# Differential-attention chunk mask as packed bfloat16 matmul operands, with the constant table laid out anew

A Trainium2 kernel in raw Bass, reviewed for correctness before it was run.

## The reference

~~~python
import math
import jax
import jax.numpy as jnp
from jax import lax
import numpy as np
D_MODEL = 1024
BATCH = 1
SEQ = 512
DEPTH = 1
CHUNK = 64
Q_BLOCK = 128
ROPE_THETA = 10000.0
NORM_EPS = 1e-6
DA_HEADS = 4
DA_QK_DIM = 64
DA_V_DIM = 2 * DA_QK_DIM
DA_WIDTH = DA_HEADS * DA_V_DIM
HG_HEADS = 4
HG_DIM = 128
HG_WIDTH = HG_HEADS * HG_DIM
RW_HEADS = 8
RW_DIM = 64
RW_WIDTH = RW_HEADS * RW_DIM
RW_DECAY_LORA = 64
RW_A_LORA = 64
RW_V_LORA = 32
RW_GATE_LORA = 128
RW_GN_EPS = 64e-5
RW_COLS = (RW_WIDTH, RW_WIDTH, RW_WIDTH, RW_DECAY_LORA, RW_A_LORA, RW_GATE_LORA)
RW_SHIFT_WIDTH = sum(RW_COLS)
RW_SPLIT_IDX = tuple(np.cumsum(RW_COLS)[:-1].tolist())
N_BRANCHES = 3
FFN_HIDDEN = -(-8 * D_MODEL // (3 * 256)) * 256
ADA_WIDTH = 6 * D_MODEL
COL_SIZES = (
    2 * DA_HEADS * DA_QK_DIM, 2 * DA_HEADS * DA_QK_DIM, DA_WIDTH,
    HG_WIDTH, HG_WIDTH, HG_WIDTH, HG_WIDTH,
    RW_SHIFT_WIDTH,
    N_BRANCHES * D_MODEL,
)
IN_COLS = sum(COL_SIZES)
SPLIT_IDX = tuple(np.cumsum(COL_SIZES)[:-1].tolist())
kernel_name = "chunk_causal_hybrid_diffattn_hgrn2_rwkv7"
def rms_norm(x, w, eps=NORM_EPS):
    xf = x.astype(jnp.float32)
    y = xf * lax.rsqrt(jnp.mean(xf * xf, axis=-1, keepdims=True) + eps)
    return (y * w.astype(jnp.float32)).astype(x.dtype)
def rope_tables(positions):
    inv_freq = ROPE_THETA ** (-jnp.arange(0, DA_QK_DIM, 2, dtype=jnp.float32) / DA_QK_DIM)
    ang = positions.astype(jnp.float32)[..., None] * inv_freq
    return jnp.cos(ang), jnp.sin(ang)
def apply_rope(x, cos, sin):
    cos = cos[:, :, None, None, :]
    sin = sin[:, :, None, None, :]
    x1, x2 = jnp.split(x, 2, axis=-1)
    return jnp.concatenate([x1 * cos - x2 * sin, x2 * cos + x1 * sin], axis=-1)
def diff_attention(q, k, v, cos, sin, lam_vecs, subln_w, layer_idx):
    Bn, Sn = q.shape[0], q.shape[1]
    q = apply_rope(q.reshape(Bn, Sn, DA_HEADS, 2, DA_QK_DIM).astype(jnp.float32), cos, sin) * (DA_QK_DIM ** -0.5)
    k = apply_rope(k.reshape(Bn, Sn, DA_HEADS, 2, DA_QK_DIM).astype(jnp.float32), cos, sin)
    v = v.reshape(Bn, Sn, DA_HEADS, DA_V_DIM).astype(jnp.float32)
    lam_init = 0.8 - 0.6 * math.exp(-0.3 * layer_idx)
    lv = lam_vecs.astype(jnp.float32)
    lam = jnp.exp(jnp.sum(lv[0] * lv[1])) - jnp.exp(jnp.sum(lv[2] * lv[3])) + lam_init
    outs = []
    for blk in range(Sn // Q_BLOCK):
        start = blk * Q_BLOCK
        end = start + Q_BLOCK
        s = jnp.einsum('bqhme,bkhme->bhmqk', q[:, start:end], k[:, :end])
        q_chunk = (start + jnp.arange(Q_BLOCK)) // CHUNK
        k_chunk = jnp.arange(end) // CHUNK
        allowed = k_chunk[None, :] <= q_chunk[:, None]
        p = jax.nn.softmax(jnp.where(allowed, s, -jnp.inf), axis=-1)
        pd = p[:, :, 0] - lam * p[:, :, 1]
        outs.append(jnp.einsum('bhqk,bkhd->bqhd', pd, v[:, :end]))
    o = jnp.concatenate(outs, axis=1)
    o = rms_norm(o, subln_w) * (1.0 - lam_init)
    return o.reshape(Bn, Sn, DA_WIDTH)
def hgrn2(f_pre, i_in, q_in, g_in, lb, norm_w):
    Bn, Sn = f_pre.shape[0], f_pre.shape[1]
    nc = Sn // CHUNK
    z = f_pre.astype(jnp.float32)
    lb = lb.astype(jnp.float32)
    log_f = jnp.logaddexp(jnp.log(lb), jnp.log1p(-lb) + jax.nn.log_sigmoid(z))
    key = (1.0 - lb) * jax.nn.sigmoid(-z)
    def to_chunks(t):
        return t.astype(jnp.float32).reshape(Bn, nc, CHUNK, HG_HEADS, HG_DIM).transpose(1, 0, 3, 2, 4)
    causal = jnp.tril(jnp.ones((CHUNK, CHUNK), dtype=bool))
    def chunk_step(state, inp):
        qc, kc, vc, lfc = inp
        b = jnp.cumsum(lfc, axis=2)
        rel = jnp.where(causal[:, :, None], b[:, :, :, None, :] - b[:, :, None, :, :], -jnp.inf)
        scores = jnp.einsum('bhqd,bhkd,bhqkd->bhqk', qc, kc, jnp.exp(rel))
        o_intra = jnp.einsum('bhqk,bhkv->bhqv', scores, vc)
        o_inter = jnp.einsum('bhqd,bhdv->bhqv', qc * jnp.exp(b), state)
        b_last = b[:, :, -1:, :]
        new_state = jnp.exp(b_last)[:, :, 0, :, None] * state + jnp.einsum(
            'bhkd,bhkv->bhdv', kc * jnp.exp(b_last - b), vc)
        return new_state, o_intra + o_inter
    s0 = jnp.zeros((Bn, HG_HEADS, HG_DIM, HG_DIM), jnp.float32)
    _, o = lax.scan(chunk_step, s0, (to_chunks(q_in), to_chunks(key), to_chunks(i_in), to_chunks(log_f)))
    o = o.transpose(1, 0, 3, 2, 4).reshape(Bn, Sn, HG_HEADS, HG_DIM)
    g = jax.nn.silu(g_in.astype(jnp.float32)).reshape(Bn, Sn, HG_HEADS, HG_DIM)
    return (rms_norm(o, norm_w) * g).reshape(Bn, Sn, HG_WIDTH)
def rwkv7(u, mu, w0, w2, a0, a2, g2, k_k, k_a, r_k, gn_w, gn_b, v_first, v_res):
    Bn, Sn = u.shape[0], u.shape[1]
    u = u.astype(jnp.float32)
    u_prev = jnp.pad(u, ((0, 0), (1, 0), (0, 0)))[:, :-1]
    u = u + (u_prev - u) * mu
    r, k, v, w_lo, a_lo, g_lo = jnp.split(u, RW_SPLIT_IDX, axis=-1)
    w = -jax.nn.softplus(-(w0 + jnp.tanh(w_lo) @ w2)) - 0.5
    decay = jnp.exp(-jnp.exp(w))
    a = jax.nn.sigmoid(a0 + a_lo @ a2)
    g = jax.nn.sigmoid(g_lo) @ g2
    if v_res is None:
        v_first = v
    else:
        v0, v1, v2 = v_res
        v = v + (v_first - v) * jax.nn.sigmoid(v0 + (v @ v1) @ v2)
    def heads(t):
        return t.reshape(Bn, Sn, RW_HEADS, RW_DIM)
    kk = heads(k * k_k)
    kk = kk * lax.rsqrt(jnp.maximum(jnp.sum(kk * kk, axis=-1, keepdims=True), 1e-24))
    k = k * (1.0 + (a - 1.0) * k_a)
    r_h, k_h, v_h, w_h, a_h = heads(r), heads(k), heads(v), heads(decay), heads(a)
    def step(state, inp):
        r_t, w_t, k_t, v_t, kk_t, a_t = inp
        sa = jnp.einsum('bhvk,bhk->bhv', state, -kk_t)
        state = (state * w_t[:, :, None, :] + sa[..., None] * (kk_t * a_t)[:, :, None, :]
                 + v_t[..., None] * k_t[:, :, None, :])
        return state, jnp.einsum('bhvk,bhk->bhv', state, r_t)
    s0 = jnp.zeros((Bn, RW_HEADS, RW_DIM, RW_DIM), jnp.float32)
    xs = tuple(t.transpose(1, 0, 2, 3) for t in (r_h, w_h, k_h, v_h, kk, a_h))
    _, o = lax.scan(step, s0, xs)
    o = o.transpose(1, 0, 2, 3)
    mean = jnp.mean(o, axis=-1, keepdims=True)
    var = jnp.mean(jnp.square(o - mean), axis=-1, keepdims=True)
    o = (o - mean) * lax.rsqrt(var + RW_GN_EPS) * gn_w.reshape(RW_HEADS, RW_DIM) + gn_b.reshape(RW_HEADS, RW_DIM)
    o = o + jnp.sum(r_h * k_h * r_k, axis=-1, keepdims=True) * v_h
    return o.reshape(Bn, Sn, RW_WIDTH) * g, v_first
def setup_inputs(seed: int = 0) -> dict:
    key = jax.random.key(seed)
    keys = jax.random.split(key, 40)
    counter = [0]
    def nk():
        counter[0] += 1
        return keys[counter[0] - 1]
    def normal(shape, scale):
        return jax.random.normal(nk(), shape, jnp.float32) * scale
    L, D = DEPTH, D_MODEL
    x = normal((BATCH, SEQ, D), 1.0)
    c = normal((BATCH, D), 1.0)
    offset = jax.random.randint(nk(), (BATCH, 1), 0, 1024, dtype=jnp.int32)
    positions = offset + jnp.arange(SEQ, dtype=jnp.int32)[None, :]
    return {
        "x": x,
        "c": c,
        "positions": positions,
        "ada_w": normal((L, D, ADA_WIDTH), 0.5 * D ** -0.5),
        "ada_b": normal((L, ADA_WIDTH), 0.01),
        "norm_mix_w": 1.0 + normal((L, D), 0.05),
        "norm_ffn_w": 1.0 + normal((L, D), 0.05),
        "w_in": normal((L, D, IN_COLS), D ** -0.5),
        "da_lambda": normal((L, 4, DA_QK_DIM), 0.1),
        "da_subln_w": 1.0 + normal((L, DA_V_DIM), 0.05),
        "hg_lb": normal((L, HG_WIDTH), 0.5),
        "hg_norm_w": 1.0 + normal((L, HG_DIM), 0.05),
        "rw_mu": jax.random.uniform(nk(), (L, RW_SHIFT_WIDTH), jnp.float32, 0.0, 1.0),
        "rw_w0": jax.random.uniform(nk(), (L, RW_WIDTH), jnp.float32, -6.0, -1.0),
        "rw_w2": normal((L, RW_DECAY_LORA, RW_WIDTH), RW_DECAY_LORA ** -0.5),
        "rw_a0": normal((L, RW_WIDTH), 0.1),
        "rw_a2": normal((L, RW_A_LORA, RW_WIDTH), RW_A_LORA ** -0.5),
        "rw_g2": normal((L, RW_GATE_LORA, RW_WIDTH), RW_GATE_LORA ** -0.5),
        "rw_k_k": 0.85 + normal((L, RW_WIDTH), 0.05),
        "rw_k_a": 1.0 + normal((L, RW_WIDTH), 0.05),
        "rw_r_k": normal((L, RW_HEADS, RW_DIM), 0.1),
        "rw_gn_w": 1.0 + normal((L, RW_WIDTH), 0.05),
        "rw_gn_b": normal((L, RW_WIDTH), 0.01),
        "rw_v0": normal((L - 1, RW_WIDTH), 0.1),
        "rw_v1": normal((L - 1, RW_WIDTH, RW_V_LORA), RW_WIDTH ** -0.5),
        "rw_v2": normal((L - 1, RW_V_LORA, RW_WIDTH), RW_V_LORA ** -0.5),
        "w_branch_a": normal((L, DA_WIDTH, D), DA_WIDTH ** -0.5),
        "w_branch_b": normal((L, HG_WIDTH, D), HG_WIDTH ** -0.5),
        "w_branch_c": normal((L, RW_WIDTH, D), RW_WIDTH ** -0.5),
        "w_out": normal((L, D, D), D ** -0.5),
        "ffn_w_in": normal((L, D, 2 * FFN_HIDDEN), D ** -0.5),
        "ffn_w_out": normal((L, FFN_HIDDEN, D), FFN_HIDDEN ** -0.5),
        "final_norm_w": 1.0 + normal((D,), 0.05),
    }
def reference(x, c, positions, ada_w, ada_b, norm_mix_w, norm_ffn_w, w_in, da_lambda, da_subln_w,
              hg_lb, hg_norm_w, rw_mu, rw_w0, rw_w2, rw_a0, rw_a2, rw_g2, rw_k_k, rw_k_a, rw_r_k,
              rw_gn_w, rw_gn_b, rw_v0, rw_v1, rw_v2, w_branch_a, w_branch_b, w_branch_c, w_out,
              ffn_w_in, ffn_w_out, final_norm_w):
    dt = x.dtype
    cos, sin = rope_tables(positions)
    lb_all = jnp.cumsum(jax.nn.softmax(hg_lb.astype(jnp.float32), axis=0), axis=0)
    lb_all = lb_all - lb_all[0]
    c_act = jax.nn.silu(c.astype(jnp.float32))
    v_first = None
    for l in range(DEPTH):
        ada = c_act @ ada_w[l].astype(jnp.float32) + ada_b[l].astype(jnp.float32)
        shift1, scale1, gate1, shift2, scale2, gate2 = [t[:, None, :] for t in jnp.split(ada, 6, axis=-1)]
        h = rms_norm(x, norm_mix_w[l]).astype(jnp.float32) * (1.0 + scale1) + shift1
        u = h.astype(dt) @ w_in[l]
        da_q, da_k, da_v, hg_f, hg_i, hg_q, hg_g, rw_u, gates = jnp.split(u, SPLIT_IDX, axis=-1)
        o_a = diff_attention(da_q, da_k, da_v, cos, sin, da_lambda[l], da_subln_w[l], l)
        o_b = hgrn2(hg_f, hg_i, hg_q, hg_g, lb_all[l], hg_norm_w[l])
        v_res = None if l == 0 else (rw_v0[l - 1], rw_v1[l - 1], rw_v2[l - 1])
        o_c, v_first = rwkv7(rw_u, rw_mu[l], rw_w0[l], rw_w2[l], rw_a0[l], rw_a2[l], rw_g2[l],
                             rw_k_k[l], rw_k_a[l], rw_r_k[l], rw_gn_w[l], rw_gn_b[l], v_first, v_res)
        g_a, g_b, g_c = jnp.split(jax.nn.sigmoid(gates.astype(jnp.float32)), N_BRANCHES, axis=-1)
        merged = g_a * (o_a @ w_branch_a[l]) + g_b * (o_b @ w_branch_b[l]) + g_c * (o_c @ w_branch_c[l])
        mix = merged.astype(dt) @ w_out[l]
        x = x + (gate1 * mix).astype(dt)
        h = rms_norm(x, norm_ffn_w[l]).astype(jnp.float32) * (1.0 + scale2) + shift2
        gate_h, up_h = jnp.split(h.astype(dt) @ ffn_w_in[l], 2, axis=-1)
        ffn = (jax.nn.silu(gate_h) * up_h) @ ffn_w_out[l]
        x = x + (gate2 * ffn).astype(dt)
    return rms_norm(x, final_norm_w)
_drawn_inputs = setup_inputs
def setup_inputs(seed=0):
    import zlib
    import numpy as np
    out = dict(_drawn_inputs(seed))
    spreads = {}
    factors = {'ada_b': 4.685,
     'norm_mix_w': 3.206,
     'norm_ffn_w': 11.448,
     'da_lambda': 5.679,
     'da_subln_w': 49.309,
     'hg_norm_w': 29.911,
     'rw_w2': 7.924,
     'rw_a0': 8.0,
     'rw_k_k': 200.0,
     'rw_k_a': 7.813,
     'rw_gn_w': 64.0,
     'rw_gn_b': 200.0}
    for name, (base, spread) in spreads.items():
        noise = np.random.default_rng([zlib.crc32(name.encode()), seed]).standard_normal(out[name].shape)
        drawn = base * np.exp(spread * noise) if base else spread * noise
        out[name] = jnp.asarray(drawn.astype(out[name].dtype))
    for name, factor in factors.items():
        out[name] = (out[name] * factor).astype(out[name].dtype)
    return out
~~~

## The kernel before

This version passed the check below.

Parts that the change does not touch are left out, as marked.

~~~python
from contextlib import ExitStack
import concourse.bass as bass
from concourse import mybir
F32 = mybir.dt.float32
F32R = mybir.dt.float32r
U8 = mybir.dt.uint8
I32 = mybir.dt.int32
ALU = mybir.AluOpType
ACT = mybir.ActivationFunctionType
AX_X = mybir.AxisListType.X
P = 128
D = 1024
T = 512
KC = D // P
TB = T // P
FFN = 2816
EPS = 1e-6
GN_EPS = 64e-5
DECAY = 0.6065306597126334
LAM_INIT = 0.2
TWO_PI = 6.283185307179586
TURN = (6.28125, 0.0019350051879882812, 3.0198680e-07)
ROUND = 12582912.0
LEVELS = 7
RW_LEVELS = 6
PAIRS = T // P
DA_Q, DA_K, DA_V, HG_F, HG_I, HG_Q, HG_G, RW_U, GATES = 0, 512, 1024, 1536, 2048, 2560, 3072, 3584, 5376
V_MU, V_W0, V_A0, V_KK, V_KA, V_RK, V_GNW, V_GNB, V_HGN, V_SUB, V_NM, V_NF, V_C, V_ADAB = (
    0, 14, 18, 22, 26, 30, 34, 38, 42, 43, 44, 52, 60, 68)
NVEC = 116
C_ID, C_ONES, C_FREQ, C_EPS, C_GEPS, C_HPI, N_FIRST = 0, 128, 256, 257, 258, 259, 260
C_BLK, C_MASK, C_MA, C_MB, C_ID64, C_SEL, C_SELT = 260, 388, 644, 772, 900, 964, 996
NCONST = C_SELT + 512
EARLY = [
    [("rw lora", 4), ("rw kk", 4)] + [(("rw kn", x_), 4) for x_ in range(2)]
    + [(("rw sums", n, x_), 4) for n in range(3) for x_ in range(2)]
    + [("rw pro", 4)] + [((what, i), 1) for i in range(1, 4) for what in ("rw first", "rw lev")] + [(("rw lev", 4), 2)]
    + [((what, c), n) for c in range(PAIRS - 1) for what, n in (("rw lo", 2), ("rw mid", 1), ("rw gap", 1), ("rw hi", 2))]
    + [(("rw fin", k), n) for k, n in enumerate((1, 1, 4, 2, 2))]
    + [("rw mean", 4), ("rw bv", 2), ("rw var", 2), ("rw g", 8), ("rw past", 8), ("rw end", 0)],
    [(("hg z", 0), 4), (("hg z", 1), 4)] + [(("hg sc", lev), 2) for lev in range(1, LEVELS + 1)]
    + [("hg past", 4), ("hg left", 2)] + [(("hg tok", c), 2) for c in range(TB)] + [("hg ss", 4), ("hg end", 0)],
    [(("da", t), 4 if t % 8 in (2, 5) else 2) for t in range(4 * TB)] + [(("da", 4 * TB + 1), 4), (("da", 4 * TB + 2), 4)]
    + [("da end", 0)],
]
E_Z, E_HQ, E_HG, E_QK, E_RW, N_EARLY = 0, 4, 8, 12, 32, 52
def e_gates(j):
    return 20 + 6 * j + (8 if j >= 2 else 0)
def early_parts():
    parts = []
    for u in range(N_EARLY):
        if E_RW <= u < E_RW + 8:
            parts += [(u // 2, u, 2 * x_, "rw", x_ == 0, x_ == 1) for x_ in range(2)]
        else:
            parts += [(u // 2, u, 2 * x_, "h", x_ == 0, x_ == 3) for x_ in range(4)]
    return parts
def stretch(place):
    total = 0
    for number, places in enumerate(EARLY):
        end = total + sum(n for _, n in places)
        for name, n in places:
            if name == place:
                return number, total, end
            total += n
    raise KeyError(place)
def panels_before(part):
    parts = early_parts()
    return parts[part][0] if part < len(parts) else N_EARLY // 2
ADA = (0, 4, 1, 5, 2, 6, 3, 7) + tuple(range(12, 20)) + tuple(range(8, 12)) + tuple(range(20, 24))
FFN_LATE = 3
COND = 6
LATE_WITH = (0, 0, 2, 2, 2, 2, 2)
RAW = 3
RING = 2
LOG_AND_EXP = 6
DOWN = 6
BANKS = 8
def panel_stream(w_in, ada_w, wbr, w_out, f_in, f_out):
    def stationary(w, col, kc=KC):
        return w.rearrange("(k p) n -> p k n", p=P)[:, 0:kc, col:col + 256]
    def moving(w, half, col):
        return w.rearrange("(k p) n -> p k n", p=P)[:, 4 * half:4 * half + 4, col:col + 512]
    first = [("first", stationary(ada_w, 256 * n)) for n in ADA[:8]]
    late = [("ada", stationary(ada_w, 256 * n)) for n in ADA[8:]]
    rw = [("w", stationary(w_in, RW_U + 256 * n)) for n in range(7)]
    out = first[:2] + rw[:1] + first[2:4] + rw[1:2] + first[4:]
# ... lines 87 to 266 left out
    b.rotate(8)
    for j in range(4):
        for g in range(2):
            for m in range(2):
                b.add("branch", j, g, m)
    for n in range(2):
        for tb in range(TB):
            b.add("out", n, tb)
    for kc in range(KC):
        b.add("h", 1, 0, kc, bank=kc % 7)
    for m in range(2):
        b.add("ffn", 0, 0, m, bank=1 + m)
    for kc in range(KC):
        b.add("h", 1, 1, kc, bank=(3, 4, 5, 6, 7, 0, 3, 4)[kc])
    for j in range(FFN // 256):
        for which in range(2):
            for m in range(2):
                if j or which:
                    b.add("ffn", j, which, m)
            if which == 0 and j >= FFN_LATE:
                late_ada()
    for tb in range(TB):
        for n in range(2):
            b.add("down", tb, n)
    assert not late
    return b
def panel_ends():
    ends = [("bank", ("rw", 2 * n + 1)) for n in range(7)]
    early = [("bank", ("early", 2 * q + 1)) for q in range(N_EARLY // 2)]
    at_hg, at_da = (panels_before(stretch(place)[1]) for place in ("rw end", "hg end"))
    ends += early[:at_hg] + [("panel used", 1), ("bank", ("hg v", TB - 1))]
    ends += early[at_hg:at_da] + [("panel used", 2), ("bank", ("da v", TB - 1))]
    ends += early[at_da:]
    ends += [("bank", ("branch", j, g, 1)) for j in range(4) for g in range(2)]
    ends += [("panel used", 3), ("bank", ("out", 0, TB - 1))] + 2 * [("bank", ("out", 1, TB - 1))]
    for j in range(FFN // 256):
        ends += [("bank", ("ffn", j, which, 1)) for which in range(2)]
    ends += [("down k", 2 * j + 2) for j in range(FFN // 256)]
    return ends
def build(nc, x, ada_w, w_in, wba, wbb, wbc, w_out, f_in, f_out, w2, a2, g2,
          vecs, consts, levels, gate_b, final_w, lam, positions, out):
    panels = panel_stream(w_in, ada_w, (wba, wbb, wbc), w_out, f_in, f_out)
    plan = bank_plan()
    with ExitStack() as ctx:
        def sb(name, shape, dt=F32):
            return ctx.enter_context(nc.sbuf_tensor(name, shape, dt))
        raw = sb("raw", [P, RAW, 2048])
        raw_low = nc.alloc_sbuf_tensor_at("raw_low", [P, RAW, 2048], F32R, offset=nc.sbuf_base - RAW * 2048 * 4)
        whi = sb("whi", [P, RING, 2048], F32R)
        wlo = sb("wlo", [P, RING, 2048], F32R)
        h_place = [nc.sbuf_base]
        hhi = sb("hhi", [P, KC, T], F32R)
        h_place.append(nc.sbuf_base)
        hlo = sb("hlo", [P, KC, T], F32R)
        cst = sb("cst", [P, NCONST])
        lev64 = sb("lev64", [P, 2 * RW_LEVELS + 1, 64], U8)
        vrow = sb("vrow", [NVEC, P])
        vc = sb("vc", [P, NVEC])
        ca = sb("ca", [P, KC])
        small = sb("small", [P, 160])
        ada_cols = sb("ada_cols", [P, 48])
        gmul = sb("gmul", [P, 2, KC])
        gate_row = sb("gate_row", [P, 2, D])
        ada_acc = sb("ada_acc", [P, 2, 2, 256])
        stage = gate_row[:, 1, :].rearrange("p (s t) -> p s t", s=2)
        early_out = nc.dram_tensor("early_out", (N_EARLY, P, T), F32, kind="Internal").ap()
        base = -(-nc.sbuf_base // 64) * 64
        size = (nc.sbuf_usable_end - base) // 64 * 64 - 64
        sb("arena_fence", [P, size // 4 - 16])
        def at(name, kb, shape, dt=F32):
            n = 2 if dt == U8 else 4
            for extent in shape[1:]:
                n *= extent
            assert kb * 1024 + n <= size, (name, kb + n / 1024, size / 1024)
            return nc.alloc_sbuf_tensor_at(name, shape, dt, offset=base + int(kb * 1024))
        x_in = at("x_in", 0, [P, TB, D])
        x_norm = at("x_norm", 16, [P, TB, D])
        h_tmp = at("h_tmp", 32, [P, 2, T])
        ca_wide = at("ca_wide", 44, [P, KC, 32])
        cond = [at(f"cond{n}", 48 + 8 * n, [P, KC, 256]) for n in range(COND)]
        third_hi = at("third_hi", 80, [P, 2048], F32R)
        third_lo = at("third_lo", 88, [P, 2048], F32R)
        lev_f32 = at("lev_f32", 40, [P, 2 * RW_LEVELS + 1, 64])
        oc_hi = at("oc_hi", 0, [P, 4, T], F32R)
        oc_lo = at("oc_lo", 8, [P, 4, T], F32R)
        R = at("R", 16, [P, 4, T])
        K = at("K", 24, [P, 4, T])
        V = at("V", 32, [P, 4, T])
        A = at("A", 40, [P, 4, T])
        B = at("B", 48, [P, 4, T])
        gate_lo = at("gate_lo", 56, [P, T])
        norms = at("norms", 58, [8, T])
        norm_hi = at("norm_hi", 66, [8, T], F32R)
        norm_lo = at("norm_lo", 68, [8, T], F32R)
        bonus_hi = at("bonus_hi", 58, [8, T], F32R)
        bonus_lo = at("bonus_lo", 60, [8, T], F32R)
        select = at("select", 97, [8, T], F32R)
        lora_w = at("lora_w", 60, [P, 2, T])
        lora_in = at("lora_in", 64, [P, T])
        u_prev = at("u_prev", 66, [P, 2, T + 1])
        decay = at("decay", 72, [P, 4, T])
        shifted = at("shifted", 80, [P, 32, 65])
        cum = at("cum", 88.125, [P, 4, T])
        squares = at("squares", 0, [P, 4, T])
        kfac = at("kfac", 8, [P, 4, T])
        restart = at("restart", 8, [P, T])
        AR = at("AR", 0, [P, 4, 8, 2, 64])
        BK = at("BK", 72, [P, 4, 8, 2, 64])
        X = at("X", 16, [P, 8, 64])
        LX = at("LX", 18, [P, 8, 64])
        XT = [at("XT0", 20, [P, 8, 64]), at("XT1", 22, [P, 8, 64])]
        UV = [[at(f"UV{p}{ab}", 24 + 4 * p + 2 * ab, [P, T]) for ab in range(2)] for p in range(2)]
        SC = [[at(f"SC{p}{ab}", 40 + 8 * p + 4 * ab, [P, 8, P]) for ab in range(2)] for p in range(2)]
        KBtok = [at(f"KBtok{ab}", 88.25 + 2 * ab, [P, T]) for ab in range(2)]
        rhs_u = at("rhs_u", 92.25, [P, 2, 256])
        M = at("M", 94.25, [P, 4, 64])
# ... lines 383 to 386 left out
        Z = at("Z", 40, [P, 4, T])
# ... lines 388 to 394 left out
        ST = at("ST", 80, [P, TB, 4, P])
        U = at("U", 80, [P, 4, T])
# ... lines 397 to 414 left out
        sg = [at("sg0", 0, [P, 3, 2, T])[:, :, :, :], at("sg1", 48, [P, 3, 2, T])[:, :, :, :]]
        sg += [nc.alloc_sbuf_tensor_at(f"sg{2 + n}", [P, 3, 2, T], F32, offset=place)[:, :, :, :] for n, place in enumerate(h_place)]
        br = [at("br0", 12, [P, 2, T])[:, :, :], at("br1", 72, [P, 2, T])[:, :, :]]
        br += [nc.alloc_sbuf_tensor_at(f"br{2 + n}", [P, 2, T], F32, offset=place + 12 * 1024)[:, :, :]
               for n, place in enumerate(h_place)]
        mg_hi = at("mg_hi", 60, [P, KC, T], F32R)
# ... lines 421 to 434 left out
        psum = [ctx.enter_context(nc.psum_tensor(f"bank{b}", [P, T], F32)) for b in range(BANKS)]
        bank_full = [ctx.enter_context(nc.semaphore(f"bank{b}_full")) for b in range(BANKS)]
        bank_free = [ctx.enter_context(nc.semaphore(f"bank{b}_free")) for b in range(BANKS)]
        raw_loaded = [ctx.enter_context(nc.semaphore(f"raw{s}_loaded")) for s in range(RAW)]
        def sem(name):
            return ctx.enter_context(nc.semaphore(name))
# ... lines 441 to 604 left out
        def blocks(tile):
            return tile[:, :, :].rearrange("p a (b t) -> p (a b) t", t=P)
        ident = cst[:, C_ID:C_ID + P]
        ones = cst[:, C_ONES:C_ONES + P]
        pair_ones = cst[:, C_BLK:C_BLK + P]
        SS_HALF = 92
        SS, RSTD, OM_MU, OM_KA, BLAST, HLAST, MX, RS, LR, NLAM, SUBW, NB, SUM, FAC = (
# ... lines 612 to 616 left out
        HALF = (slice(0, 64), slice(64, 128))
        def chunks(tile):
            return tile[:, :, :].rearrange("p a (c t) -> p (a c) t", t=64)
        O = AR[:, :, :, :, :].rearrange("p a c w t -> p (a c) w t")[:, :, 0, :]
# ... lines 621 to 628 left out
        def _(sp):
            sp.dma_start(vrow[:, :], vecs).then_inc(s_vectors_in, 16)
            sp.dma_start(cst[:, 0:N_FIRST], consts[:, 0:N_FIRST]).then_inc(s_constants_in, 16)
            for tb in range(TB):
                sp.dma_start(x_in[:, tb, :], x[tb * P:tb * P + P, :]).then_inc(s_x_in[tb], 16)
# ... lines 634 to 655 left out
        def _(pool):
            pool.wait_ge(*full("row", 7))
            pool.dma_start(cst[:, N_FIRST:NCONST], consts[:, N_FIRST:NCONST]).then_inc(s_constants_late, 16)
            pool.dma_start(lev_f32[:, :, :], levels.rearrange("p (l c) -> p l c", c=64)).then_inc(s_masks_in, 16)
            def gate_bias(g):
# ... lines 661 to 669 left out
            pool.wait_ge(s_constants_late, 16)
            nc.gpsimd.tensor_copy(select[:, :], cst[0:8, C_SELT:C_SELT + T]).then_inc(s_rw_select, 1)
            pool.wait_ge(s_rw_select, up(s_rw_select))
            pool.wait_ge(s_rw_state, 1)
# ... lines 674 to 718 left out
        def _(act):
            do = nc.scalar.activation
            split_next = [0]
            def load_log_and_exp():
                nc.scalar.add_instruction(mybir.InstLoadActFuncSet(
                    name=nc.get_next_instruction_name(), act_func_set_id=LOG_AND_EXP, ins=[], outs=[]))
            def split_hi():
# ... lines 726 to 751 left out
            def norm_root(k, tb, src, dst):
# ... lines 753 to 757 left out
                act.wait_ge(s_act_step, up(s_act_step))
                do(col(RSTD + tb), col(SS + tb), ACT.Sqrt, scale=1.0 / D, bias=cst[:, C_EPS:C_EPS + 1])\
                    .then_inc(s_rms, 1)
                act.wait_ge(s_rms, up(s_rms))
# ... lines 762 to 976 left out
            for c in range(4):
                act.wait_ge(*full("rw var", c))
                ps = bank_of("rw var", c)
                do(epi[:, c, :], ps[:, :], ACT.Ln, scale=1.0 / 64, bias=cst[:, C_GEPS:C_GEPS + 1])\
                    .then_inc(free_sem("rw var", c), 1)
                act.wait_ge(*freed("rw var", c))
# ... lines 983 to 1036 left out
            act.wait_ge(*freed("hg sc", LEVELS - 1, 1))
            for ab, rows in enumerate(HALF):
                do(ST[rows, :, :, 64 * ab:64 * ab + 64], near[rows, :, :, :], ACT.Copy).then_inc(s_hg_near, 1)
                act.wait_ge(s_hg_near, up(s_hg_near))
            do(ST[HALF[1], :, :, 0:64].rearrange("p c h t -> p (c h) t"),
               bcast(cst[HALF[1], C_ONES:C_ONES + 64].unsqueeze(1), 64, 16, 64), ACT.Copy, scale=0.0).then_inc(s_hg_near, 1)
            act.wait_ge(s_hg_near, up(s_hg_near))
            for half in range(2):
# ... lines 1045 to 1072 left out
            for h in range(4):
                act.wait_ge(*full("hg ss", h))
                ps = bank_of("hg ss", h)
                do(Z[:, h, :], ps[:, :], ACT.Ln, scale=1.0 / P, bias=cst[:, C_EPS:C_EPS + 1])\
                    .then_inc(free_sem("hg ss", h), 1)
                act.wait_ge(*freed("hg ss", h))
# ... lines 1079 to 1094 left out
            for t_ in range(4 * TB + 5):
# ... lines 1096 to 1125 left out
                elif h >= 0 and t_ % 4 == 2:
                    act.wait_ge(*full("da ss", h))
                    ps = bank_of("da ss", h)
                    do(att2[:, :], ps[:, :], ACT.Ln, scale=1.0 / P, bias=cst[:, C_EPS:C_EPS + 1])\
                        .then_inc(free_sem("da ss", h), 1)
                    act.wait_ge(*freed("da ss", h))
# ... lines 1132 to 1193 left out
            for tb in range(TB):
                half_squares(tb, 0)
                do(col(SS_HALF), col(SS + tb), ACT.Identity, scale=1.0 / D, bias=cst[:, C_EPS:C_EPS + 1])\
                    .then_inc(s_act_step, 1)
                act.wait_ge(s_act_step, up(s_act_step))
# ... lines 1199 to 1203 left out
        def _(dve):
# ... lines 1205 to 1445 left out
            def four(ap):
                return ap.rearrange("p (h t) -> p h t", h=4)
            def lmask(i, upper, rows=slice(0, P)):
                return bcast(lev64[rows, 2 * i + upper, :].unsqueeze(1), rows.stop - rows.start, 8, 64)
            def angles(x_):
                dst = ang[:, x_, :]
                if x_:
                    dve.wait_ge(s_positions_in, 16)
                    v.tensor_copy(ang[:, 2, :], pos_i[:, :]).then_inc(s_dve_step, 1)
                    dve.wait_ge(s_dve_step, up(s_dve_step))
                    ts(ang[:, 2, :], ang[:, 2, :], cst[:, C_FREQ:C_FREQ + 1], ALU.mult).then_inc(s_dve_step, 1)
                    dve.wait_ge(s_dve_step, up(s_dve_step))
                ts(turns[:, :], ang[:, 2, :], 1.0 / TWO_PI, ALU.mult, 0.0 if x_ else 0.25, ALU.add)\
# ... lines 1459 to 1473 left out
                dve.wait_ge(s_angles, up(s_angles))
            id8 = bcast(cst[:, C_ID64:C_ID64 + 64].unsqueeze(1), P, 8, 64)
            fac = col(FAC, 32).rearrange("p (a c) -> p a c", c=8)
            def begin_inverse(n):
                v.tensor_copy(XT[n % 2][:, :, :], id8).then_inc(s_dve_step, 1)
                dve.wait_ge(s_dve_step, up(s_dve_step))
                for ab in range(2):
                    for g in range(2):
                        dve.wait_ge(*full("rw sc", n, ab, g))
                        ps = bank_of("rw sc", n, ab, g)
                        mask = cst[:, C_MASK + P * ab:C_MASK + P * ab + P]
                        tt(SC[n % 2][ab][:, 4 * g:4 * g + 4, :], four(ps[:, :]), bcast(mask.unsqueeze(1), P, 4, P), ALU.mult)\
                            .then_inc(free_sem("rw sc", n, ab, g), 1)
# ... lines 1487 to 1850 left out
        def _(pe):
# ... lines 1852 to 1863 left out
            def end(instruction, *use):
                instruction.then_inc(bank_full[plan.of[use][0]], 1)
            def mm(out_, lhsT, rhs, start=True, stop=True):
                return t.matmul(out_, lhsT, rhs, start=start, stop=stop, skip_group_check=True)
            def next_panel():
                m = m_next[0]
# ... lines 1870 to 1872 left out
            def split3(ps, w, x_, first, last):
                mm(ps, w[0], x_[0], first, False)
                mm(ps, w[0], x_[1], False, False)
                return mm(ps, w[1], x_[0], False, last)
            def stationary_unit(slot, m, xs, kcs, *use, h_from=None):
                ps = begin(*use)
# ... lines 1879 to 1958 left out
            ps = begin("vectors")
            end(t.transpose(ps[:, 0:NVEC], vrow[:, :], cst[0:NVEC, C_ID:C_ID + NVEC]), "vectors")
            def row(f):
                src = loaded(pe, first_at[f]).rearrange("p (k n) -> p k n", k=KC)
                ps = begin("row", f)
                for k in range(KC):
                    rows = slice(32 * (k % 4), 32 * (k % 4) + 32)
                    last = mm(ps[rows, 0:256], ca_wide[:, k, :], src[:, k, :], k < 4, k >= KC - 4)
                end(last, "row", f)
            def unit_part(slot, n, tiles, kcs):
# ... lines 1969 to 1982 left out
            def constants_alone(count):
                for _ in range(count):
                    mm(units[0][0][:, 0:256], ident, cst[:, 0:256])
            constants_alone(16)
            pe.wait_ge(s_ca_wide, 1)
# ... lines 1988 to 2040 left out
            for c in range(4):
                last = mm(ps[0:8, :], cst[:, C_SEL + 8 * c:C_SEL + 8 * c + 8], squares[:, c, :], c == 0, c == 3)
            end(last, "rw kk")
            for x_ in range(2):
# ... lines 2045 to 2047 left out
            for c in range(4):
                ps = begin("rw kn", c)
                mm(ps[:, :], select[:, P * c:P * c + P], norm_hi[:, :], True, False)
                end(mm(ps[:, :], select[:, P * c:P * c + P], norm_lo[:, :], False, True), "rw kn", c)
            for x_ in range(2):
                early(("rw sums", 0, x_))
            pe.wait_ge(s_rw_rkk, 4)
            ps = begin("rw bonus")
            for c in range(4):
                last = mm(ps[0:8, :], cst[:, C_SEL + 8 * c:C_SEL + 8 * c + 8], decay[:, c, :], c == 0, c == 3)
            end(last, "rw bonus")
            for x_ in range(2):
# ... lines 2060 to 2112 left out
            def read_values(c, ab):
# ... lines 2114 to 2119 left out
                for g in range(2):
                    for hl in range(4):
                        mm(ps[g][new, 64 * hl:64 * hl + 64], sc[:, 4 * g + hl, 0:64], uv[:, head_cols(hl, g)], hl == 0, False)
            def read_state(c, ab):
                new = HALF[1 - ab]
                ps = [bank_of("rw r", c, ab, g) for g in range(2)]
                pe.wait_ge(s_rw_state, 2 * c + ab + 1)
                for hl in range(4):
                    for g in range(2):
                        last = mm(ps[g][new, 64 * hl:64 * hl + 64], AR[HALF[g], hl, 2 * c + ab, 0, :], M[HALF[g], hl, :], False, True)
                        if hl == 3:
                            end(last, "rw r", c, ab, g)
            def out_cols(hl, ab):
                return slice(P * hl + 64 * ab, P * hl + 64 * ab + 64)
            def out_state(c, ab):
                ps = bank_of("rw o", c) if ab else begin("rw o", c)
                for hl in range(4):
                    for g in range(2):
                        mm(ps[HALF[g], out_cols(hl, ab)], M[HALF[g], hl, :], AR[HALF[g], hl, 2 * c + ab, 1, :],
                           ab == 0 and hl == 0, False)
            def out_chunk(c, ab):
                ps = bank_of("rw o", c)
                for hl in range(4):
                    for g in range(2):
                        last = mm(ps[HALF[g], out_cols(hl, ab)], UV[c % 2][ab][:, head_cols(hl, g)],
                                  SC[c % 2][ab][:, 4 * g + hl, 64:128], False, True)
                if ab:
                    end(last, "rw o", c)
# ... lines 2148 to 2237 left out
            for c in range(4):
                ps = begin("rw bv", c)
                mm(ps[:, :], select[:, P * c:P * c + P], bonus_hi[:, :], True, False)
                end(mm(ps[:, :], select[:, P * c:P * c + P], bonus_lo[:, :], False, True), "rw bv", c)
            early("rw var")
            pe.wait_ge(s_rw_sq, 1)
# ... lines 2244 to 2255 left out
            for lev in range(LEVELS):
# ... lines 2257 to 2266 left out
                for half in range(2):
                    ps = begin("hg sc", lev, half)
                    for c in range(2):
                        for h in range(4):
                            for ab, rows in enumerate(HALF):
                                toks = slice((4 * half + 2 * c + ab) * 64, (4 * half + 2 * c + ab) * 64 + 64)
                                last = mm(ps[rows, 256 * c + 64 * h:256 * c + 64 * h + 64], k_[:, h, toks], q[:, h, toks])
                    end(last, "hg sc", lev, half)
            early(("hg sc", LEVELS))
            pe.wait_ge(s_hg_lev, LEVELS)
            pe.wait_ge(s_hg_e_rel, 2 * LEVELS - 1)
            for half in range(2):
                ps = begin("hg x", half)
                for c in range(2):
                    for h in range(4):
                        t0 = (2 * half + c) * P
                        last = mm(ps[HALF[0], 256 * c + 64 * h:256 * c + 64 * h + 64], k_lev[:, h, t0:t0 + 64],
                                  q_lev[:, h, t0 + 64:t0 + P])
                end(last, "hg x", half)
            early("hg past")
            early("hg left")
            pe.wait_ge(s_hg_e_left, 4 * (TB - 1))
            for c in range(TB - 1):
                ps = begin("hg tok", c)
                for h in range(4):
                    last = t.transpose(ps[:, h * P:h * P + P], Hk[:, h, c * P:c * P + P], ident)
                end(last, "hg tok", c)
            early(("hg tok", 0))
            for c in range(TB - 1):
                pe.wait_ge(*freed("hg tok", c))
                ps = begin("hg s", c)
                for h in range(4):
                    last = mm(ps[:, h * P:h * P + P], k_tok[:, c, h * P:h * P + P], Hv[:, c, h * P:h * P + P])
                end(last, "hg s", c)
            early(("hg tok", 1))
            pe.wait_ge(s_hg_near, 3)
            for half in range(2):
                pe.wait_ge(*freed("hg x", half))
            pe.wait_ge(s_hg_q_b, 1)
            for c in range(TB):
                if c == 2:
                    early(("hg tok", 2))
                if c:
                    pe.wait_ge(*freed("hg s", c - 1))
                ps = begin("hg o", c)
                for h in range(4):
                    o, v_ = ps[:, h * P:h * P + P], Hv[:, c, h * P:h * P + P]
                    last = mm(o, v_, ST[:, c, h, :], True, c == 0)
                    if c:
                        last = mm(o, Hs[:, c, h, :], Hq[:, h, c * P:c * P + P], False, True)
                end(last, "hg o", c)
            early(("hg tok", 3))
            early("hg ss")
            pe.wait_ge(s_hg_sq, 1)
            for h in range(4):
                ps = begin("hg ss", h)
                end(mm(ps[:, :], ones, k_lev[:, h, :]), "hg ss", h)
            def scores(t_):
                h, i = divmod(t_, TB)
                n = (i + 1) * P
                ps = [begin("da s", t_, m) for m in range(2)]
                for m, rows in enumerate(HALF):
                    mm(ps[m][:, 0:n], qk[rows, 0, h, i * P:i * P + P], qk[rows, 1, h, 0:n], True, False)
                for m, rows in enumerate(HALF):
                    end(mm(ps[m][:, n - P:n], cst[rows, C_MA:C_MA + P], cst[rows, C_MB:C_MB + P], False, True),
                        "da s", t_, m)
            def first_scores(tb):
                if tb == 2:
                    pe.wait_ge(s_roped, 2)
                    scores(0)
            moving_units(h_in, [("da v", tb) for tb in range(TB)], past_block=first_scores)
            scores(1)
            for t_ in range(4 * TB + 3):
                if t_ >= 6 and t_ % 4 == 2:
                    pe.wait_ge(s_da_sq, (t_ - 6) // 4 + 1)
                    ps = begin("da ss", (t_ - 6) // 4)
                    end(mm(ps[:, :], ones, att2[:, :]), "da ss", (t_ - 6) // 4)
                if t_ + 2 < 4 * TB:
                    scores(t_ + 2)
                if ("da", t_) in dict(EARLY[2]):
                    early(("da", t_))
                if 1 <= t_ <= 4 * TB:
                    h, i = divmod(t_ - 1, TB)
                    pe.wait_ge(*freed("da pt", t_ - 1))
                    if i == 0:
                        po = begin("da o", h)
                    for j in range(i + 1):
                        last = mm(po[:, i * P:i * P + P], v_tok[:, j, h * P:h * P + P],
                                  probT[(t_ - 1) % 2][:, j * P:j * P + P], j == 0, j == i)
                    if i == TB - 1:
                        end(last, "da o", h)
                if t_ < 4 * TB:
                    pe.wait_ge(s_da_p, t_ + 1)
                    ps = begin("da pt", t_)
                    for j in range(t_ % TB + 1):
                        last = t.transpose(ps[:, j * P:j * P + P], prob[:, t_ % 3, 0, j * P:j * P + P], ident)
                    end(last, "da pt", t_)
            pe.wait_ge(s_da_lo, 4)
            for j in range(4):
                for g, source in enumerate(((oa_hi, oa_lo), (ob_hi, ob_lo))):
                    slot = next_panel()
                    for m in range(2):
                        stationary_unit(slot, m, source, 4, "branch", j, g, m)
            tiles = [begin("out", 0, tb) for tb in range(TB)]
            for half in range(2):
                slot = next_panel()
                for tb, ps in enumerate(tiles):
                    for k in range(4):
                        kk, cols_, toks = 4 * half + k, slice(T * k, T * k + T), slice(tb * P, tb * P + P)
                        if tb == 0:
                            pe.wait_ge(s_merged, kk + 1)
                        last = split3(ps[:, :], (mg_hi[:, kk, toks], mg_lo[:, kk, toks]),
                                      (hi_slots[slot][:, cols_], lo_slots[slot][:, cols_]), kk == 0, kk == KC - 1)
                    if half:
                        end(last, "out", 0, tb)
                if not half:
                    last.then_inc(s_panel_used, 1)
            out_slots = [next_panel(), next_panel()]
            for tb in range(TB):
                if tb == 3:
# ... lines 2387 to 2399 left out
                    pe.wait_ge(s_h_lo, 8 + 8 * q + kc + 1)
                    for m, ps in enumerate(first):
                        at_ = slice(256 * kc + P * m, 256 * kc + P * m + P)
                        last = split3(ps[:, toks], (hi_slots[slot][:, at_], lo_slots[slot][:, at_]),
                                      (hhi[:, kc, toks], hlo[:, kc, toks]), kc == 0, kc == KC - 1)
                        if q and kc == KC - 1:
                            end(last, "ffn", 0, 0, m)
            first_units(0, range(6))
            second_transposes(1, range(6))
            first_units(0, range(6, KC))
            first_units(1, range(2))
            second_transposes(1, range(6, 8))
            first_units(1, range(2, KC))
            for j in range(FFN // 256):
                for which in range(2):
                    if j or which:
                        slot = next_panel()
                        for m in range(2):
                            stationary_unit(slot, m, h_in, KC, "ffn", j, which, m)
                    if which == 0 and FFN_LATE <= j < FFN_LATE + 4:
                        late_ada()
            tiles = [[begin("down", tb, n) for n in range(2)] for tb in range(TB)]
            def down(slot, kk, tb, n):
                toks, col0 = slice(tb * P, tb * P + P), D * (kk % 2) + T * n
                return split3(tiles[tb][n][:, :], (d_hi[:, kk % DOWN, toks], d_lo[:, kk % DOWN, toks]),
                              (hi_slots[slot][:, col0:col0 + T], lo_slots[slot][:, col0:col0 + T]), kk == 0, kk == FFN // P - 1)
            for kk in range(FFN // P - 4):
                if kk % 2 == 0:
                    slot = next_panel()
                pe.wait_ge(s_d_lo, kk + 1)
                for tb in range(TB):
                    for n in range(2):
                        last = down(slot, kk, tb, n)
                last.then_inc(s_down_k, 1)
            last_slots = [next_panel(), next_panel()]
            pe.wait_ge(s_d_lo, FFN // P)
            for tb in range(TB):
                for n in range(2):
                    for kk in range(FFN // P - 4, FFN // P):
                        last = down(last_slots[(kk - (FFN // P - 4)) // 2], kk, tb, n)
                    end(last, "down", tb, n)
def constants():
    import numpy as np
    c = np.zeros((P, NCONST), np.float32)
    i = np.arange(P)
    c[:, C_ID:C_ID + P] = np.eye(P)
    c[:, C_ONES:C_ONES + P] = 1.0
    c[:, C_BLK:C_BLK + P] = i[:, None] // 64 == i[None, :] // 64
    j = np.arange(64)
    strict, incl = j[:, None] < j[None, :], j[:, None] <= j[None, :]
    k_part, b_part = np.hstack([strict, incl]), np.hstack([-1.0 * strict, incl])
    c[:, C_MASK:C_MASK + P] = np.vstack([k_part, b_part])
    c[:, C_MASK + P:C_MASK + 2 * P] = np.vstack([b_part, k_part])
    c[:, C_ID64:C_ID64 + 64] = np.vstack([np.eye(64), np.eye(64)])
    for row in (0, 64):
        c[row, C_MA:C_MA + 64] = 1.0
        c[row, C_MB + 64:C_MB + P] = -2.0 ** 100
    c[:, C_FREQ] = np.float32(10000.0) ** (-(2 * (i % 32)).astype(np.float32) / np.float32(64))
    c[i % 64 < 32, C_FREQ] *= -1.0
    c[:, C_EPS], c[:, C_GEPS], c[:, C_HPI] = EPS, GN_EPS, TWO_PI / 4
    for b in range(4):
        c[:, C_SEL + 8 * b + 2 * b] = i < 64
        c[:, C_SEL + 8 * b + 2 * b + 1] = i >= 64
        c[2 * b, C_SELT + P * b:C_SELT + P * b + 64] = 1.0
        c[2 * b + 1, C_SELT + P * b + 64:C_SELT + P * b + P] = 1.0
    lev = np.zeros((P, 2 * RW_LEVELS + 1, 64), np.float32)
    i64 = i % 64
    for n in range(RW_LEVELS):
        s = 1 << n
        same = i64[:, None] // (2 * s) == j[None, :] // (2 * s)
        lev[:, 2 * n, :] = same & (i64[:, None] % (2 * s) >= s) & (j[None, :] % (2 * s) < s)
        lev[:, 2 * n + 1, :] = same & (i64[:, None] % (2 * s) < s) & (j[None, :] % (2 * s) >= s)
    lev[:, 2 * RW_LEVELS, :] = i64[:, None] == j[None, :]
    return c, lev.reshape(P, -1)
def kernel(**inputs):
    import numpy as np
    import concourse.bacc as bacc
    from concourse.bass_utils import run_bass_kernel_spmd
    a = {k: np.ascontiguousarray(v) for k, v in inputs.items()}
    names = ("rw_mu", "rw_w0", "rw_a0", "rw_k_k", "rw_k_a", "rw_r_k", "rw_gn_w", "rw_gn_b",
             "hg_norm_w", "da_subln_w", "norm_mix_w", "norm_ffn_w", "c", "ada_b")
    vecs = np.concatenate([a[n].reshape(-1, P) for n in names])
    consts, levels = constants()
    arrays = {
        "x": a["x"][0], "ada_w": a["ada_w"][0], "w_in": a["w_in"][0],
        "w_a": a["w_branch_a"][0], "w_b": a["w_branch_b"][0], "w_c": a["w_branch_c"][0],
        "w_out": a["w_out"][0], "f_in": a["ffn_w_in"][0], "f_out": a["ffn_w_out"][0],
        "w2": a["rw_w2"][0], "a2": a["rw_a2"][0], "g2": a["rw_g2"][0],
        "vecs": vecs, "consts": consts, "levels": levels,
        "gate_b": a["ada_b"][0], "final_w": a["final_norm_w"], "lam": a["da_lambda"].reshape(-1),
        "positions": a["positions"][0],
    }
    nc = bacc.Bacc("TRN2", target_bir_lowering=False, num_devices=1)
    aps = [nc.dram_tensor(f"in_{k}", v.shape, mybir.dt.from_np(v.dtype), kind="ExternalInput").ap()
           for k, v in arrays.items()]
    aps.append(nc.dram_tensor("out_x", (T, D), F32, kind="ExternalOutput").ap())
    build(nc, *aps)
    r = run_bass_kernel_spmd(nc, [{f"in_{k}": v for k, v in arrays.items()}], core_ids=[0])
    return r.results[0]["out_x"].reshape(1, T, D)
~~~

## The change

The chunk-causal mask of the differential attention is added to the scores by a rank-one matmul that puts -2^100 on the forbidden quarter of the diagonal block. Its two factors hold only 0, 1 and -2^100, all exact in bfloat16, so the float32 matmul can become a cheaper bfloat16 one. The constants are packed two to a word inside the same float32 table, and a bfloat16 tensor named `causal` is laid over those words. The table shrinks by 124 columns and the later constants move down.

~~~diff
--- before.py
+++ after.py
@@ -3,8 +3,9 @@
 from concourse import mybir
 F32 = mybir.dt.float32
 F32R = mybir.dt.float32r
 U8 = mybir.dt.uint8
+BF16 = mybir.dt.bfloat16
 I32 = mybir.dt.int32
 ALU = mybir.AluOpType
 ACT = mybir.ActivationFunctionType
 AX_X = mybir.AxisListType.X
@@ -28,9 +29,9 @@
 V_MU, V_W0, V_A0, V_KK, V_KA, V_RK, V_GNW, V_GNB, V_HGN, V_SUB, V_NM, V_NF, V_C, V_ADAB = (
     0, 14, 18, 22, 26, 30, 34, 38, 42, 43, 44, 52, 60, 68)
 NVEC = 116
 C_ID, C_ONES, C_FREQ, C_EPS, C_GEPS, C_HPI, N_FIRST = 0, 128, 256, 257, 258, 259, 260
-C_BLK, C_MASK, C_MA, C_MB, C_ID64, C_SEL, C_SELT = 260, 388, 644, 772, 900, 964, 996
+C_BLK, C_MASK, C_MA, C_MB, C_ID64, C_SEL, C_SELT = 260, 388, 648, 712, 776, 840, 872
 NCONST = C_SELT + 512
 EARLY = [
     [("rw lora", 4), ("rw kk", 4)] + [(("rw kn", x_), 4) for x_ in range(2)]
     + [(("rw sums", n, x_), 4) for n in range(3) for x_ in range(2)]
@@ -317,9 +318,11 @@
         h_place = [nc.sbuf_base]
         hhi = sb("hhi", [P, KC, T], F32R)
         h_place.append(nc.sbuf_base)
         hlo = sb("hlo", [P, KC, T], F32R)
+        cst_place = nc.sbuf_base
         cst = sb("cst", [P, NCONST])
+        causal = nc.alloc_sbuf_tensor_at("causal", [P, 2, P], BF16, offset=cst_place + 4 * C_MA)
         lev64 = sb("lev64", [P, 2 * RW_LEVELS + 1, 64], U8)
         vrow = sb("vrow", [NVEC, P])
         vc = sb("vc", [P, NVEC])
         ca = sb("ca", [P, KC])
@@ -2327,10 +2330,9 @@
                 ps = [begin("da s", t_, m) for m in range(2)]
                 for m, rows in enumerate(HALF):
                     mm(ps[m][:, 0:n], qk[rows, 0, h, i * P:i * P + P], qk[rows, 1, h, 0:n], True, False)
                 for m, rows in enumerate(HALF):
-                    end(mm(ps[m][:, n - P:n], cst[rows, C_MA:C_MA + P], cst[rows, C_MB:C_MB + P], False, True),
-                        "da s", t_, m)
+                    end(mm(ps[m][:, n - P:n], causal[rows, 0, :], causal[rows, 1, :], False, True), "da s", t_, m)
             def first_scores(tb):
                 if tb == 2:
                     pe.wait_ge(s_roped, 2)
                     scores(0)
@@ -2450,11 +2452,13 @@
     k_part, b_part = np.hstack([strict, incl]), np.hstack([-1.0 * strict, incl])
     c[:, C_MASK:C_MASK + P] = np.vstack([k_part, b_part])
     c[:, C_MASK + P:C_MASK + 2 * P] = np.vstack([b_part, k_part])
     c[:, C_ID64:C_ID64 + 64] = np.vstack([np.eye(64), np.eye(64)])
+    ONE, FAR = 0x3F803F80, 0xF180F180
+    bits = c.view(np.uint32)
     for row in (0, 64):
-        c[row, C_MA:C_MA + 64] = 1.0
-        c[row, C_MB + 64:C_MB + P] = -2.0 ** 100
+        bits[row, C_MA:C_MA + 32] = ONE
+        bits[row, C_MB + 32:C_MB + 64] = FAR
     c[:, C_FREQ] = np.float32(10000.0) ** (-(2 * (i % 32)).astype(np.float32) / np.float32(64))
     c[i % 64 < 32, C_FREQ] *= -1.0
     c[:, C_EPS], c[:, C_GEPS], c[:, C_HPI] = EPS, GN_EPS, TWO_PI / 4
     for b in range(4):
~~~

## The check

The check is the build for the chip, then a run in the instruction-level simulator with its race detector on. The run must end, and the outputs must be finite and agree with the reference within bounds. The ways it can end:

A. it passes
B. a data race: two accesses to the same memory (SBUF, PSUM or DRAM) that nothing orders, a PSUM bank conflict among them
C. a semaphore race: a wait that different increments can meet, or an increment or clear that is not ordered with a wait and can change what the wait sees
D. deadlock or hang: instructions wait on each other for ever, whether the build finds the cycle, the simulator stops, or the run times out
E. NaN or inf turns up in an output or on the way
F. wrong values: finite, but they differ from the reference by more than the check allows
G. a read of memory that was never written or still holds another tile's data, or an access out of bounds
H. the build refuses the kernel: no space, an operand or instruction that the hardware rules do not allow, or a check of the builder such as low-precision accumulation
I. the chip stops the program with an error

## The review, before the run

**Table layout.** `C_MASK` takes 388 to 644. `C_MA` is 648, `C_MB` 712, `C_ID64` 776, `C_SEL` 840 and `C_SELT` 872. The widths are 64, 64, 64, 32 and 512 words, so each field ends exactly where the next begins and `NCONST` is 1384. Columns 644 to 647 are zeros and are loaded. The visible readers (`id8`, the `C_SEL + 8 * c` slices and the copy into `select`) all go through the names.

**The alias.** `cst_place = nc.sbuf_base` is taken just before `sb("cst", ...)`, the same pattern as `h_place`. The tensors from `raw` to `hlo` are multiples of 16 KiB or 24 KiB per partition, so no padding slips in between. `causal` starts at byte 4*648 = 2592, which is 81*32, and spans 2*128*2 = 512 bytes, which is words 648 to 775. `causal[:, 0, :]` is therefore the `C_MA` field and `causal[:, 1, :]` the `C_MB` field. bfloat16 needs only 2-byte alignment by the Trainium skill's SBUF page. Overlaying an allocated tensor is already done by `raw_low`.

**Bit patterns.** 0x3F80 is 1.0 in bfloat16. 0xF180 has the sign set, exponent 227 and mantissa 0, which is -2^100. Thirty-two words of `ONE` give elements 0 to 63 of the first factor. Words 32 to 63 of `C_MB` give elements 64 to 127 of the second. That is the old mask: the first 64 queries against the last 64 keys. Both halves of each word are equal, so byte order inside a word cannot matter. Read as float32 the words are finite, and the load is float32 to float32 without a cast. `bits` is a view of the contiguous `c`, so the writes reach the returned array.

**Uninitialised reads.** Rows other than 0 and 64 are zero from `np.zeros`. The load of `cst[:, N_FIRST:NCONST]` covers words 260 to 1383 on all 128 partitions, so every byte of `causal` is written.

**Ordering.** The only visible writer is that load, which increments `s_constants_late`. TensorE read the same kind of late constants before the change, both `C_SEL` in "rw kk" and `C_MA` in the scores. The chain that orders those reads is untouched. Nothing visible writes `cst` again later.

**PSUM.** For each `m`, the float32 matmul with start True writes `ps[m][:, 0:n]`. The mask matmul with start False then adds to `ps[m][:, n - P:n]`, columns the first has just set. The Trainium skill's PSUM page says a matmul without the first flag adds where the written bit is set, so operand dtype does not enter. The output stays float32. Both matmuls on one bank use the same 64-row group, and the two groups use different banks. `skip_group_check=True` remains.

**Semaphores.** `end(...)` still gives one increment of `bank_full` per `("da s", t_, m)`. Counts, `begin` and the bank plan do not change.

**Operand rules.** Both mask operands are bfloat16, [64, 128] each, starting at partition 0 or 64. Unlike float32, this dtype takes the separate weight load, possibly the fast one. The unit column step is within what the TensorE page allows, and no fresh wait is attached here.

**Space.** `cst` shrinks by 496 bytes. `base` is rounded to 64 again and `size` is computed from it, so arena offsets stay aligned and the asserts gain room.

**Numerics.** The sum has one nonzero product, exactly -2^100 or 0, accumulated in float32. Masked scores underflow to zero in the exponential as before, and other scores receive an exact zero.

**Least trust.** The bfloat16 matmul deserves the least, because no other use of that dtype is visible. If the builder demanded a low-precision permission for bfloat16 operands, it would refuse here. The accumulator and output are float32, so that is unlikely. A reader of `C_MA` as float32 in the omitted lines would be the other risk.

Chances: A 90%, B 1%, C 0.5%, D 0.5%, E 1%, F 2%, G 1%, H 3.5%, I 0.5%.

Forecast: A.

## The result

The version read memory that it had not written, or went out of bounds.

~~~text
RuntimeError: Attempt to read data for sbuf tensor causal_50 (id: 13) accessed memory that's potentially conflicting with
  - cst (line 313, 
~~~

## The repair

A later version passed the same check. Against the failing version:

~~~diff
--- before.py
+++ after.py
@@ -313,21 +313,19 @@
             return ctx.enter_context(nc.sbuf_tensor(name, shape, dt))
         raw = sb("raw", [P, RAW, 2048])
         raw_low = nc.alloc_sbuf_tensor_at("raw_low", [P, RAW, 2048], F32R, offset=nc.sbuf_base - RAW * 2048 * 4)
         whi = sb("whi", [P, RING, 2048], F32R)
         wlo = sb("wlo", [P, RING, 2048], F32R)
         h_place = [nc.sbuf_base]
         hhi = sb("hhi", [P, KC, T], F32R)
         h_place.append(nc.sbuf_base)
         hlo = sb("hlo", [P, KC, T], F32R)
-        cst_place = nc.sbuf_base
         cst = sb("cst", [P, NCONST])
-        causal = nc.alloc_sbuf_tensor_at("causal", [P, 2, P], BF16, offset=cst_place + 4 * C_MA)
         lev64 = sb("lev64", [P, 2 * RW_LEVELS + 1, 64], U8)
         vrow = sb("vrow", [NVEC, P])
         vc = sb("vc", [P, NVEC])
         ca = sb("ca", [P, KC])
         small = sb("small", [P, 160])
         ada_cols = sb("ada_cols", [P, 48])
         gmul = sb("gmul", [P, 2, KC])
         gate_row = sb("gate_row", [P, 2, D])
         ada_acc = sb("ada_acc", [P, 2, 2, 256])
@@ -602,18 +600,19 @@
         def second_ring(n):
             return h_tmp2[:, n % 2, 256 * (n // KC):256 * (n // KC) + 256]
         def second_half(tile, n):
             return tile[:, n % KC, 256 * (n // KC):256 * (n // KC) + 256]
         def second_by_act(n):
             return n % 2 == 0 if n >= KC else n % 3 == 0
         def blocks(tile):
             return tile[:, :, :].rearrange("p a (b t) -> p (a b) t", t=P)
         ident = cst[:, C_ID:C_ID + P]
+        causal = cst[:, C_MA:C_MA + P].bitcast(BF16)
         ones = cst[:, C_ONES:C_ONES + P]
         pair_ones = cst[:, C_BLK:C_BLK + P]
         SS_HALF = 92
         SS, RSTD, OM_MU, OM_KA, BLAST, HLAST, MX, RS, LR, NLAM, SUBW, NB, SUM, FAC = (
             0, 4, 8, 22, 42, 74, 90, 96, 98, 100, 101, 104, 110, 116)
         def col(k, n=1):
             return small[:, k:k + n]
         def blk16(k):
             return small[:, k:k + 16]
@@ -2325,19 +2324,19 @@
                 ps = begin("hg ss", h)
                 end(mm(ps[:, :], ones, k_lev[:, h, :]), "hg ss", h)
             def scores(t_):
                 h, i = divmod(t_, TB)
                 n = (i + 1) * P
                 ps = [begin("da s", t_, m) for m in range(2)]
                 for m, rows in enumerate(HALF):
                     mm(ps[m][:, 0:n], qk[rows, 0, h, i * P:i * P + P], qk[rows, 1, h, 0:n], True, False)
                 for m, rows in enumerate(HALF):
-                    end(mm(ps[m][:, n - P:n], causal[rows, 0, :], causal[rows, 1, :], False, True), "da s", t_, m)
+                    end(mm(ps[m][:, n - P:n], causal[rows, 0:P], causal[rows, P:2 * P], False, True), "da s", t_, m)
             def first_scores(tb):
                 if tb == 2:
                     pe.wait_ge(s_roped, 2)
                     scores(0)
             moving_units(h_in, [("da v", tb) for tb in range(TB)], past_block=first_scores)
             scores(1)
             for t_ in range(4 * TB + 3):
                 if t_ >= 6 and t_ % 4 == 2:
                     pe.wait_ge(s_da_sq, (t_ - 6) // 4 + 1)
~~~

## Which parts matter

Each of these was run through the same check:

- only the part of the repair at lines 611 to 611 (from `ones = cst[:, C_ONES:C_ONES + P]`) of the failing version: was refused by the build ("IndexError: too many indices for AP: access pattern is 2-dimensional, but 3 were indexed /   line 2340, in _: moving_units(h_in, [("da v", tb) for tb in range(TB)], past_block=first_scores) /   line 1906, in moving_units: past_block(tb)")
- only the part of the repair at lines 2334 to 2334 (from `end(mm(ps[m][:, n - P:n], causal[rows, 0, :], causal[rows, 1, :], Fals`) of the failing version: was refused by the build ("IndexError: slice (Some(0), Some(128), None) for dimension 1 is out of range [0, 2] for [128, 2, 128] /   line 2339, in _: moving_units(h_in, [("da v", tb) for tb in range(TB)], past_block=first_scores) /   line 1905, in moving_units: past_block(tb)")
- the repair without its part at lines 322 to 324 (from `cst_place = nc.sbuf_base`) of the failing version: passed the check
- the repair without its part at lines 2334 to 2334 (from `end(mm(ps[m][:, n - P:n], causal[rows, 0, :], causal[rows, 1, :], Fals`) of the failing version: was refused by the build ("IndexError: too many indices for AP: access pattern is 2-dimensional, but 3 were indexed /   line 2338, in _: moving_units(h_in, [("da v", tb) for tb in range(TB)], past_block=first_scores) /   line 1904, in moving_units: past_block(tb)")

## Why

The fault is a read through one tensor handle of bytes that were written only through another. The change adds a second SBUF tensor over part of the constant table:

`causal = nc.alloc_sbuf_tensor_at("causal", [P, 2, P], BF16, offset=cst_place + 4 * C_MA)`

Its 512 bytes per partition are words 648 to 775 of `cst`. The change adds one user of that name, the mask matmul in `scores`, which reads `causal[rows, 0, :]` and `causal[rows, 1, :]`. Nothing writes `causal`. The bytes arrive through the other handle:

`pool.dma_start(cst[:, N_FIRST:NCONST], consts[:, N_FIRST:NCONST])`

The simulator keeps track of which tensor the bytes belong to. After that load they are bytes of `cst`. When TensorE reaches the first mask matmul, it asks to read them as `causal`, a tensor that never received a write. The simulator refuses such a read, and the message names both parties: "Attempt to read data for sbuf tensor causal_50 (id: 13) accessed memory that's potentially conflicting with" and then "cst (line 313,". Line 313 is the `return ctx.enter_context(nc.sbuf_tensor(name, shape, dt))` inside `sb`, where `cst` is allocated. By the layout arithmetic nothing is out of bounds, and the bytes do hold the intended values. What fails is the ownership of the memory, not its address or content.

The repair keeps one tensor and reads it through a view:

`causal = cst[:, C_MA:C_MA + P].bitcast(BF16)`

This is an access pattern of `cst` itself: 128 float32 words become 256 bfloat16 elements. Reads through it are reads of the tensor that the load wrote. Because the view is two-dimensional, the matmul has to become `causal[rows, 0:P]` and `causal[rows, P:2 * P]`, which select the same two fields as before.

The runs of parts sort the lines. The view alone was refused by the build with "too many indices for AP", since the matmul still used three indices. The new matmul indexing alone was refused because 0 to 128 does not fit the middle dimension of `[128, 2, 128]`. The view and the new indexing therefore belong together, and the view is the part that removes the fault.

Deleting `cst_place` and the `alloc_sbuf_tensor_at` line is only tidying: the repair without that deletion passed. So the overlay may exist; it is the read through it that is refused.

The repair is a cure as far as the checker's rule goes. The same bytes are read with the same dtype at the same place, and no semaphore changes. Its pass also shows that the table layout, the packed bit patterns and the bfloat16 mask matmul were sound, because, apart from how the operands are indexed, the repair leaves all of them as they were.

The message is cut off after "line 313,", so it does not show whether more tensors were listed. Nor does it name the operand or the trip. In code order the first call is `scores(0)` inside `first_scores`. A version that kept the overlay and first wrote the mask through `causal` is not run.

## On a chip

Probably only the checker objects. The Trainium skill's SBUF page describes an engine operand as a start address with steps and counts, with nothing about which tensor name wrote the bytes, and the repaired version reads the same bytes behind the same semaphores and passes. No run on a chip is shown.

## The review in hindsight

The review missed the fault and gave its letter 1%. Two steps went wrong. One was "so every byte of `causal` is written", which counted a load into `cst` as a write of `causal`. The review treated initialisation as a property of addresses alone, although the simulator also tracks which tensor the bytes belong to.

The other was "Overlaying an allocated tensor is already done by `raw_low`." The line for `raw_low` shows only an allocation. An overlapping allocation that is never used can pass the check, as the run that kept the unused overlay later showed. It says nothing about reading through one handle what another handle wrote. Whether `raw_low` is written through its own name was not checked.

The diff, read with the words about another tile's data in outcome G, was enough to suspect it. The name `causal` is new there, with one definition and one reading line, so it has no writer anywhere. Other overlaid names have a visible write: `lev_f32[:, :, :]` as a DMA destination and `select[:, :]` as a copy output are written through their own handles.

The arithmetic on the layout, the bit patterns and the PSUM accumulation was right, and the repaired version bears it out. "Least trust" went to the bfloat16 matmul and not to the alias.

## What to carry to other kernels

When a change lays a second tensor over an existing one, list the writers and readers of each handle separately. A handle that is read but never written under its own name can be refused by the simulator even though its bytes are initialised and correctly ordered. To read the same bytes as another dtype, take a `bitcast` view of the tensor that was written, and check that the index rank at every use matches the view. An overlapping allocation that builds elsewhere is no precedent for reading across handles.
